# A change to a kernel

A Trainium2 kernel in raw Bass. Each change is traced through the code before it is run; then its result is given, and at the end why.

## The inputs

From the reference program:

~~~python
D_MODEL = 2048
BATCH = 1
SEQ = 256
DEPTH = 1
A_HEADS = 16
A_KV_HEADS = 4
A_HEAD_DIM = 64
A_GROUP = A_HEADS // A_KV_HEADS
WINDOW = 128
A_BLOCK = 128
A_Q_WIDTH = A_HEADS * A_HEAD_DIM
A_KV_WIDTH = A_KV_HEADS * A_HEAD_DIM
N_BUCKETS = 32
MAX_DISTANCE = 128
B_HEADS = 4
B_KEY_DIM = 128
B_VAL_DIM = 256
B_QK_WIDTH = B_HEADS * B_KEY_DIM
B_V_WIDTH = B_HEADS * B_VAL_DIM
B_GATE_RANK = 16
B_GATE_TAU = 16.0
B_CHUNK = 64
D_FF = -(-(8 * D_MODEL) // (3 * 256)) * 256
EPS = 1e-6
NEG_INF = -1e30
IN_SPLITS = (A_Q_WIDTH, A_KV_WIDTH, A_KV_WIDTH,
             B_QK_WIDTH, B_QK_WIDTH, B_V_WIDTH, B_GATE_RANK, B_V_WIDTH,
             D_MODEL, D_MODEL)
IN_WIDTH = sum(IN_SPLITS)
CHUNK = 64
Q_BLOCK = 128
CONV_WIDTH = 1024
CONV_K = 3
MLA_HEADS = 16
Q_LORA = 512
KV_LORA = 512
QK_NOPE = 128
QK_ROPE = 64
V_HEAD = 128
MLA_WIDTH = MLA_HEADS * V_HEAD
ROPE_THETA = 10000.0
MEM_TOKENS = 256
MEM_HEADS = 4
MEM_HEAD_DIM = 256
MEM_WIDTH = MEM_HEADS * MEM_HEAD_DIM
def setup_inputs(seed=0):
    out = dict(first_inputs(seed))
    for name, value in second_inputs(seed + 1).items():
        if name != "x":
            out[name + "_2"] = value
    return out
def setup_inputs(seed=0):
    import zlib
    import numpy as np
    out = dict(_drawn_inputs(seed))
    spreads = {}
    factors = {'norm_mix_g': 3.198,
     'sinks': 20.586,
     'b_gate': 3.283,
     'gla_norm_g': 7.158,
     'norm_ffn_g': 3.615,
     'norm_g_2': 4.453,
     'mla_q_norm_g_2': 39.067,
     'mla_kv_norm_g_2': 45.684,
     'mla_qn_nope_g_2': 40.134,
     'mla_qn_rope_g_2': 56.894,
     'mla_kn_nope_g_2': 42.416,
     'mla_kn_rope_g_2': 60.505,
     'mem_norm_g_2': 36.856,
     'mem_qn_g_2': 38.818,
     'mem_kn_g_2': 44.351}
    for name, (base, spread) in spreads.items():
        noise = np.random.default_rng([zlib.crc32(name.encode()), seed]).standard_normal(out[name].shape)
        drawn = base * np.exp(spread * noise) if base else spread * noise
        out[name] = __import__('jax').numpy.asarray(drawn.astype(out[name].dtype))
    for name, factor in factors.items():
        out[name] = (out[name] * factor).astype(out[name].dtype)
    return out
~~~

## The kernel

This version passes the check below. Parts that the changes do not touch are left out, as marked.

~~~python
from contextlib import ExitStack, contextmanager
import numpy as np
import concourse.bass as bass
from concourse import mybir
ALU = mybir.AluOpType
ACT = mybir.ActivationFunctionType
AX = mybir.AxisListType
F32 = mybir.dt.float32
F32R = mybir.dt.float32r
I32 = mybir.dt.int32
P = 128
S = 256
T = S // P
D = 2048
KT = D // P
CW = 512
# ... lines 17 to 24 left out
FT = FF // P
# ... lines 26 to 46 left out
GAINS = (("norm_mix_g", 16), ("norm_ffn_g", 16), ("norm_g_2", 16), ("mem_norm_g_2", 16), ("mla_q_norm_g_2", 4),
         ("mla_kv_norm_g_2", 4), ("conv_w_2", 24), ("mla_qn_nope_g_2", 1), ("mla_kn_nope_g_2", 1),
         ("mem_qn_g_2", 2), ("mem_kn_g_2", 2), ("norm_final_g", 16))
GCOL = {}
_o = 0
for _n, _w in GAINS:
    GCOL[_n] = _o
# ... lines 54 to 89 left out
class Count:
    def __init__(self):
        self.n, self.i, self.stride = 0, None, 0
    def at(self, k=0):
        v = self.n + k
        return v if self.i is None else v + self.i * self.stride
    def next(self, by=1):
        self.n += by
        return self.at()
    def rounds(self, size, k=0):
        v = (self.n + k) // size
        return v if self.i is None else v + self.i * (self.stride // size)
# ... lines 102 to 115 left out
def need(eng, sem, value):
    if isinstance(value, int) and value <= 0:
        return
    eng.wait_ge(sem, value)
class Chunk:
    def __init__(self, name, x, x0, kts, per, w, weight, col, step=0, row=0):
        self.name, self.x, self.x0, self.kts, self.per, self.w, self.row = name, x, x0, kts, per, w, row
        self.weight, self.col, self.step = weight, col, step
# ... lines 124 to 174 left out
FG = FT // 4
# ... lines 176 to 178 left out
def build(nc, ap, out, scratch):
    SEG = segments()
    ALL = [(c, k) for _, n, cs in SEG for k in range(n) for c in cs]
    with ExitStack() as ctx:
        def sb(name, shape, dt=F32):
            return ctx.enter_context(nc.sbuf_tensor(name, shape, dt))
        def sem(name):
            return ctx.enter_context(nc.semaphore(name))
# ... lines 187 to 192 left out
        xres = sb("xres", [P, T, D])
        stage = sb("stage", [P, 4, CW])
        work = sb("work", [P, 2048])
        etmp = sb("etmp", [P, T, CW])
# ... lines 197 to 204 left out
        sm = sb("sm", [P, 128])
# ... lines 206 to 209 left out
        def area(kb, nkb):
            return arena[:, int(kb * 256):int((kb + nkb) * 256)]
        bias_t = area(0, 16).rearrange("p (h k) -> p h k", h=AH)
        qaT = area(16, 8).rearrange("p (h s) -> p h s", h=8)
        kaT = area(24, 4).rearrange("p (h s) -> p h s", h=4)
        va = area(28, 2).rearrange("p (t n) -> p t n", t=T)
        qb = area(30, 4).rearrange("p (t n) -> p t n", t=T)
        kb = area(34, 4).rearrange("p (t n) -> p t n", t=T)
        vb = area(38, 8).rearrange("p (t n) -> p t n", t=T)
        ob = area(46, 8).rearrange("p (t n) -> p t n", t=T)
        loga = area(0, 4).rearrange("p (t n) -> p t n", t=T)
        qdT = area(4, 4).rearrange("p (h s) -> p h s", h=BH)
        kdT = area(8, 4).rearrange("p (h s) -> p h s", h=BH)
        state = area(12, 2).rearrange("p (b n) -> p b n", b=2)
        w_up17 = area(14, 2)
        gla_g = area(16, 1)
        att = area(17, 1).rearrange("p (t n) -> p t n", t=T)
        og = area(18, 2).rearrange("p (t n) -> p t n", t=T)
        dec = area(20, 0.0625)
        glT = area(21, 1)
        gtmp = work[:, 0:1024].rearrange("p (t n) -> p t n", t=T)
        bias_row = work[0:AH, 0:BIASW]
        onehot = work[0:NB, 512:512 + BIASW]
        rel_b = work[0:NB, 1024:1024 + AH]
        bmask = work[0:AH, 1536:1536 + BIASW]
        merged1 = area(22, 16).rearrange("p (k t n) -> p k t n", k=4, t=T)
        side1 = area(0, 16).rearrange("p (k t n) -> p k t n", k=4, t=T)
        ffT = area(0, 44).rearrange("p (k s) -> p k s", s=S)
        fin_g = area(8, 8)
        memx = area(28, 16).rearrange("p (t n) -> p t n", t=T)
        memkT = work[:].rearrange("p (h k s) -> p h k s", h=EH, k=2)
        mem_scores, mem_probs = area(38, 2), area(40, 2)
        memv = area(44, 8).rearrange("p (t n) -> p t n", t=T)
        cgt = area(0, 4).rearrange("p (t n) -> p t n", t=T)
        bgt = area(4, 4).rearrange("p (t n) -> p t n", t=T)
        vT = arena[:, 8 * 256:8 * 256 + 4 * (S + 2)].rearrange("p (k s) -> p k s", k=4)
        cvT = work[:, 0:1024]
        merged2 = area(16, 16).rearrange("p (k t n) -> p k t n", k=4, t=T)
        silz = area(32, 16).rearrange("p (k t n) -> p k t n", k=4, t=T)
        side2 = area(48, 4).rearrange("p (t n) -> p t n", t=T)
        side3 = area(0, 16).rearrange("p (k t n) -> p k t n", k=4, t=T)
        kx_mla = area(14, 2)
        rot = work[:, 12 * DN:12 * DN + 256].rearrange("p (k h n) -> p k h n", k=4, h=2)
        squares = work[:, 0:12 * DN].rearrange("p (k n) -> p k n", k=12)
        qs = area(0, 3).rearrange("p (t n) -> p t n", t=T)
        qnT = area(3, 2).rearrange("p (h s) -> p h s", h=2)
        qrT = area(5, 1)
        knT = area(7, 2).rearrange("p (h s) -> p h s", h=2)
# ... lines 258 to 263 stand in the diff
        r_half, r_square = sm[:, 114:116], sm[:, 116:118]
        r_mem, r_mem_half = sm[:, 118:120], sm[:, 120:122]
        r_two, r_two_square, r_two_square_half = sm[:, 122:124], sm[:, 124:126], sm[:, 126:128]
        def cols(x, k):
            return x[:, k] if len(x.shape) == 4 else x[:, :, k * CW:(k + 1) * CW]
        acc = [ctx.enter_context(nc.psum_tensor(f"acc{i}", [P, T, 512], F32)) for i in range(2)]
        bankt = ctx.enter_context(nc.psum_tensor("banks", [P, 4, 512], F32))
        landed = [sem(f"landed{i}") for i in range(RAW)]
        hi_done, lo_done = sem("hi_done"), sem("lo_done")
        w_used = sem("w_used")
        acc_free = [sem("acc_free0"), sem("acc_free1")]
        unit_src, unit_done, unit_free = sem("unit_src"), sem("unit_done"), sem("unit_free")
        act_req, act_done = sem("act_req"), sem("act_done")
        step = sem("step")
        astep = sem("astep")
# ... lines 279 to 284 stand in the diff
        block = ctx.enter_context(nc.Block())
        def weight_src(c, g, i):
            w = ap[c.weight]
            col = c.col if c.step == 0 else c.col + i * c.step
            v = w.rearrange("(k p) n -> p k n", p=P)[:, c.row + g * c.per:c.row + (g + 1) * c.per, :]
            return v[:, :, bass.ds(col, c.w)]
        @block.sync
        def _(sp):
            sp.dma_start(xres[:], ap["x"].rearrange("(t p) n -> p t n", p=P)).then_inc(x_in, 16)
            G = Count()
            for name, n, chunks in SEG:
                def granule(dst_size, src, shape):
                    need(sp, lo_done, G.at(1 - RAW))
                    s = G.slot(RAW)
                    dst = raw[:, s, 0:dst_size].rearrange("p (k n) -> p k n", k=shape)
                    sp.dma_start(dst, src).then_inc(landed[s], 16)
                    G.n += 1
                def body(i):
                    for c in chunks:
                        for g in range(c.grans):
                            granule(c.per * c.w, weight_src(c, g, i), c.per)
                if n <= 2:
                    for i in range(n):
                        body(i)
                else:
                    with engine_loop(sp, n, {G: sum(c.grans for c in chunks)}) as i:
                        body(i)
                if name == "kva":
                    sp.wait_ge(b_ready, 16)
                    shifted = bass.AP(scratch.tensor, P - 1, [[BIASW, P], [P * (BIASW + 1), AH], [1, 2 * P]])
                    sp.dma_start(bias_t, shifted).then_inc(b_ready, 16)
            for k in range(D // CW):
                sp.wait_ge(out_ready, k + 1)
                sp.dma_start(out.rearrange("(t p) n -> p t n", p=P)[:, :, k * CW:(k + 1) * CW],
                             xres[:, :, k * CW:(k + 1) * CW]).then_inc(stored, 16)
            sp.wait_ge(stored, 16 * (D // CW))
        @block.tensor
        def _(pe):
            G, C, U, XS = Count(), Count(), Count(), Count()
            mm = pe.matmul
            def granule(c, g, bank, first_k=0, last_k=None):
                pe.wait_ge(lo_done, G.at(1))
                s = G.slot(SPL)
                per, w = c.per, c.w
                hi = w_hi[:, s, 0:per * w].rearrange("p (k n) -> p k n", k=per)
                lo = w_lo[:, s, 0:per * w].rearrange("p (k n) -> p k n", k=per)
                for k in range(per):
# ... lines 332 to 589 left out
            for k in range(3):
                with_turn(next_one("w_out"), cols(xres, k))
            with_turn(chunks[0], cols(xres, 3), (0, 2, 4, 6))
            chunk(chunks[1])
            def ffn_pair(mem=None):
# ... lines 595 to 597 left out
                if mem is None:
                    chunk(chunks[1])
                else:
                    with_turn(chunks[1], cols(memx, mem))
# ... lines 602 to 630 left out
            def down_pass(o, part):
                for j in range(FG):
                    FS.n += 1
                    pe.wait_ge(ff_split, FS.n)
                    if part and j in (2, 3):
                        turn_quarter(cols(xres, j - 2))
                    b = 4 * ((part * FG + j) % 2)
                    end = j == FG - 1
# ... lines 639 to 655 left out
            def first_mem_gate(c):
                need(pe, acc_free[C.slot(2)], C.rounds(2))
                for g in range(c.grans):
                    if g in (0, 2, 4, 6):
                        activations()
                    if g in (2, 3):
                        turn_quarter(cols(xres, g))
# ... lines 663 to 704 left out
            def with_pair(name, at, more=None):
                c = find(name)
                need(pe, acc_free[C.slot(2)], C.rounds(2))
                for g in range(c.grans):
                    if g == at:
                        unit(turn_pair)
                        unit(turn_pair)
                        if more:
                            unit(more)
# ... lines 714 to 788 left out
        class Walk:
# ... lines 790 to 811 left out
            def some(self, n):
                self.ahead(min(n, self.head(self.next - 1, None) - self.part))
            def more(self):
                self.ahead(min(2, self.head(self.next - 1, None) - self.part))
# ... lines 816 to 852 left out
        def _(act):
# ... lines 854 to 875 left out
            def split_unit(dst, kt, gain=None):
                act.wait_ge(unit_done, W.U.at(1))
                b = W.bank()
                act.wait_ge(act_req, W.R.at(1))
                if gain is None:
                    ins = act.activation(XH[dst][:, kt:kt + 2, :].rearrange("p k s -> p (k s)"), b, ACT.Copy)
                else:
                    for k in range(2):
                        ins = act.activation(XH[dst][:, kt + k, :], b[:, k * S:(k + 1) * S], ACT.Copy,
                                             scale=gcol[:, gain + k:gain + k + 1])
                ins.then_inc(act_done, 1)
                W.R.next()
                W.U.n += 1
            def norm_split(dst, kt0, kts, gain):
                for p in range(kts // 2):
                    split_unit(dst, kt0 + 2 * p, gain + 2 * p)
            def product_and_turn(dst, gain=None):
                for k in range(4):
                    plain()
                    W.some(1)
                    for p in range(2):
                        split_unit(dst, 4 * k + 2 * p, None if gain is None else gain + 4 * k + 2 * p)
# ... lines 898 to 902 left out
            def half_tanh(dst, c):
                a = acc[W.C.slot(2)]
                half = r_half if c.name == "ffn_gate" else r_two_half if c.name in SECOND else None
                if half is None:
# ... lines 907 to 910 left out
            def evac_tanh(c):
                act.wait_ge(act_req, W.R.at(1))
                half_tanh(etmp[:], c).then_inc(act_done, 1)
# ... lines 914 to 921 left out
            def gated(*into):
                for dst in into or (None,):
                    W.split_next()
                    if dst is None:
# ... lines 926 to 929 left out
                    W.more()
            def softmax(heads, width, x=work):
                for h in range(heads):
                    act.wait_ge(act_req, W.R.at(1))
                    w, o = width(h)
                    act.activation(x[:, o:o + w], x[:, o:o + w], ACT.Exp, bias=sm[:, 16 + h:17 + h],
                                          accum_out=sm[:, 24 + h:25 + h]).then_inc(act_done, 1)
# ... lines 937 to 947 left out
            norm_split("A", 0, KT, GCOL["norm_mix_g"])
# ... lines 949 to 963 left out
            for g in range(AKV):
# ... lines 965 to 976 left out
                split_unit("B", 2 * g)
# ... lines 978 to 1015 left out
            for h in range(BH):
# ... lines 1017 to 1020 left out
                split_unit("B", 8 + 2 * h)
# ... lines 1022 to 1026 left out
            product_and_turn("B", GCOL["norm_ffn_g"])
            def ffn_pass(units=2, mem=None):
                gated()
                skip_units(units)
                plain()
                if mem is not None:
                    for kt in (4 * mem, 4 * mem + 2):
                        split_unit("A", kt, GCOL["mem_norm_g_2"] + kt)
            n = FF // CW
            ffn_pass(0)
            act.dma_start(memx, ap["mem_2"].rearrange("(t p) n -> p t n", p=P)).then_inc(mem_in, 16)
            for k in range(4):
                ffn_pass(mem=k)
            with engine_loop(act, (n - 7) // 2, {W.G: 32, W.E: 32, W.C: 4, W.R: 2, W.U: 4}):
                ffn_pass()
                ffn_pass()
            W.next += 2 * (n - 9)
            ffn_pass()
            ffn_pass()
            skip_units(2)
            plain()
            skip_units(2)
            plain()
            skip_units(2)
            plain()
            def hidden_split(j):
                act.wait_ge(act_req, W.R.at(1))
                if j == FG + 4:
                    act.dma_start(fin_g, ap["norm_final_g"].rearrange("(a n) -> a n", a=1).to_broadcast([P, D])).then_inc(fin_in, 16)
                b, o = 4 * (j % 2), 4 * (j % FG)
                for k in range(4):
                    ins = act.activation(XH["B"][:, b + k, :], ffT[:, o + k, :], ACT.Copy)
                ins.then_inc(act_done, 1)
                W.R.next()
            hidden_split(0)
            plain()
            for j in range(1, FG):
                hidden_split(j)
                W.ahead(4)
            hidden_split(FG)
            W.split_next()
            W.E.n += FT
            for j in range(FG + 1, 2 * FG):
                hidden_split(j)
                W.ahead(4)
                if j in (FG + 2, FG + 3):
                    for kt in (4 * (j - FG - 2), 4 * (j - FG - 2) + 2):
                        split_unit("A", kt, GCOL["norm_final_g"] + kt)
            W.split_next()
# ... lines 1076 to 1083 stand in the diff
                W.split_next()
                done_chunk()
                W.background(2)
                W.back(2)
                for hh in range(2):
                    W.back(2)
                    W.back(2)
                    softmax(2, lambda t: (256, t * 256), mem_scores)
                    W.back(1)
                    W.back(1)
                    W.back(1)
                    skip_units(4)
                    split_unit("B", 8 + 4 * h2 + 2 * hh)
                W.back_end()
            plain(4)
            def conv_split(h):
                for p in range(2):
                    act.wait_ge(act_req, W.R.at(1))
                    kt = 4 * h + 2 * p
                    act.activation(XH["B"][:, kt:kt + 2, :].rearrange("p k s -> p (k s)"), cvT[:, p * 512:(p + 1) * 512],
                                   ACT.Copy).then_inc(act_done, 1)
                    W.R.next()
                    skip_units(1)
            W.split_next()
            W.split_next()
            skip_units(T)
            W.E.n += (CQ_HEAD // 2) + 1
            plain()
            W.more()
            for p in range(2):
                split_unit("B", 8 + 2 * p, GCOL["mla_q_norm_g_2"] + 2 * p)
            plain()
            W.more()
            for p in range(2):
                split_unit("B", 12 + 2 * p, GCOL["mla_kv_norm_g_2"] + 2 * p)
            skip_units(1)
            for h in range(2):
                plain()
                if h == 1:
                    W.more()
                    conv_split(0)
                plain(2)
                skip_units(2)
                gated()
            mla_cc = next(cc for nm, _, cc in SEG if nm == "mla")
            def mla_pair(pr, turn=False):
                o = (0, 3, 7, 10)[pr]
# ... lines 1131 to 1159 left out
            for p in range(KT // 2):
                W.back(GM_BACK[p])
                split_unit("B", 2 * p)
# ... lines 1163 to 1167 left out
        def _(dve):
# ... lines 1169 to 1182 left out
            TT, TS, STT, CP = dve.tensor_tensor, dve.tensor_scalar, dve.scalar_tensor_tensor, dve.tensor_copy
            def ttr(o, a, b, acc_):
                return dve.tensor_tensor_reduce(out=o, in0=a, in1=b, scale=1.0, scalar=0.0, op0=ALU.mult, op1=ALU.add,
                                                accum_out=acc_)
            def rsqrt(n, dim):
# ... lines 1188 to 1192 left out
                for _ in range(3):
                    TT(q, y, y, ALU.mult).then_inc(step, 1)
# ... lines 1195 to 1199 left out
            def row_rstd(x, w):
                nq = w // CW
                for t in range(T):
                    for q in range(nq):
                        v = x[:, t, q * CW:(q + 1) * CW]
                        ttr(etmp[:, q % 2, :], v, v, sm[:, 4 + t * nq + q:5 + t * nq + q]).then_inc(step, 1)
# ... lines 1206 to 1215 left out
            def row_part(x, k):
                for t in range(T):
                    v = x[:, t, k * CW:(k + 1) * CW]
                    ins = ttr(etmp[:, t, :], v, v, sm[:, 4 + 4 * t + k:5 + 4 * t + k])
# ... lines 1220 to 1225 left out
            def turn_and_split(dst, kt0, kts, gain, fill, back=()):
                n, lag = kts // 2, 2
                for p in range(n + lag):
# ... lines 1229 to 1234 left out
                    if p >= lag:
                        low_part(dst, kt0 + 2 * (p - lag), None if gain is None else gain + 2 * (p - lag), asked=not back)
# ... lines 1237 to 1239 left out
            def low_part(dst, kt, gain=None, asked=False):
# ... lines 1241 to 1246 left out
                if gain is None:
                    TT(lo[:, kt:kt + 2, :].rearrange("p k s -> p (k s)"), b,
# ... lines 1249 to 1266 left out
            def turned_quarter(dst, k, gain=None, meanwhile=None):
# ... lines 1268 to 1271 left out
                W.some(1)
                if meanwhile:
                    meanwhile()
                for p in range(2):
                    kt = 4 * k + 2 * p
                    low_part(dst, kt, None if gain is None else gain + kt, asked=True)
# ... lines 1278 to 1306 left out
            def take_sigmoid():
                W.split_next()
                leave_gate(this())
                W.more()
            def take_silu(dst, c=None):
                if c is None:
# ... lines 1313 to 1315 left out
                W.more()
                STT(dst, etmp[:], 1.0, a[:], ALU.add, ALU.mult).then_inc(acc_free[W.C.slot(2, -1)], 1)
# ... lines 1318 to 1326 left out
            def take_add_times(dst, side):
# ... lines 1328 to 1334 left out
                TT(dst, dst, side, ALU.add).then_inc(step, 1)
# ... lines 1336 to 1343 left out
            def take(c):
# ... lines 1345 to 1351 left out
                if c.name in GATED:
# ... lines 1353 to 1355 left out
                    STT(into, etmp[:], 1.0, a[:], ALU.add, ALU.mult).then_inc(acc_free[W.C.slot(2, -1)], 1)
                elif c.name == "conv_out":
# ... lines 1358 to 1361 left out
                    TT(total, total, side, ALU.add).then_inc(step, 1)
# ... lines 1363 to 1378 left out
            two = gcol[:, GCOL["norm_final_g"]:GCOL["norm_final_g"] + KT]
            TT(two, two, gcol[:, GCOL["norm_g_2"]:GCOL["norm_g_2"] + KT], ALU.mult).then_inc(step, 1)
# ... lines 1381 to 1383 left out
            norm_split("A", 0, KT, GCOL["norm_mix_g"], xres[:], D)
# ... lines 1385 to 1433 left out
            for j in range(2):
# ... lines 1435 to 1439 left out
                for t in range(T):
                    for half in range(2):
                        slot = W.U.slot(4, first + 2 * t + half)
                        if first and t == 1 and half == 1:
                            dve.wait_ge(b_in, 16 * 3)
                            dve.wait_ge(unit_done, W.U.at(1))
                            TT(bias_row, W.bank()[0:AH, 0:BIASW], bmask, ALU.add).then_inc(unit_free, 1)
# ... lines 1447 to 1478 left out
            for g in range(AKV):
                for b in range(T):
# ... lines 1481 to 1489 left out
                    for u in range(2):
                        dve.wait_ge(unit_done, W.U.at(1))
                        bt = bias_t[:, AG * g:AG * (g + 1), 256 - nk:256].rearrange("p (a b) k -> p b a k", b=2)[:, u]
                        TT(work[:, u * 2 * nk:(u + 1) * 2 * nk].rearrange("p (h k) -> p h k", h=2),
# ... lines 1494 to 1501 left out
                    TT(m4, m4, sk, ALU.max).then_inc(step, 1)
                    dve.wait_ge(step, V.next())
                    TT(e4, sk, m4, ALU.subtract).then_inc(step, 1)
# ... lines 1505 to 1515 left out
                    TT(sm[:, 24:28], sm[:, 24:28], sm[:, 32:36], ALU.add).then_inc(step, 1)
# ... lines 1517 to 1530 left out
                    TT(y.rearrange("p (a b n) -> p a b n", a=2, b=2), W.bank()[:, 0:256].rearrange("p (a b n) -> p a b n", a=2, b=2),
# ... lines 1532 to 1554 left out
            for t in range(T):
# ... lines 1556 to 1564 left out
                TT(loga[:, t, :], loga[:, t, :], gtmp[:, t, :], ALU.subtract).then_inc(step, 1)
# ... lines 1566 to 1568 left out
            for t in range(T):
# ... lines 1570 to 1581 left out
                TT(kd_slot, kb[:, t, :], gtmp[:, 1, :], ALU.mult).then_inc(step, 1)
# ... lines 1583 to 1587 left out
                TT(kb[:, t, :], kb[:, t, :], gtmp[:, 0, :], ALU.mult).then_inc(unit_free, 1)
# ... lines 1589 to 1607 left out
            for h in range(BH):
# ... lines 1609 to 1622 left out
                        CP(state[:, 1, :], W.bank()[:, 0:BV]).then_inc(unit_free, 1)
                        dve.wait_ge(unit_free, W.U.next())
                    else:
                        STT(state[:, (n + 1) % 2, :], state[:, n % 2, :], dec[:, h * 4 + n:h * 4 + n + 1],
                                 W.bank()[:, 0:BV], ALU.mult, ALU.add).then_inc(unit_free, 1)
                        dve.wait_ge(unit_free, W.U.next())
                def take_out(t, h=h):
                    dve.sem_inc(unit_src, 1)
                    SRC.n += 1
                    W.back(1 if t == 0 else 3)
                    dve.wait_ge(unit_done, W.U.at(1))
                    CP(og[:, t, :], W.bank()[:, 0:BV]).then_inc(unit_free, 1)
                    dve.wait_ge(unit_free, W.U.next())
                    ttr(etmp[:, 0, 0:BV], og[:, t, :], og[:, t, :], sm[:, t:t + 1]).then_inc(step, 1)
                    dve.wait_ge(step, V.next())
                new_state(0)
                take_out(0)
                new_state(1)
                new_state(2)
                take_out(1)
                rsqrt(2, BV)
                for t in range(T):
                    STT(og[:, t, :], og[:, t, :], sm[:, 2 + t:3 + t], gla_g, ALU.mult, ALU.mult).then_inc(step, 1)
                    dve.wait_ge(step, V.next())
                TT(W.slot().rearrange("p (t n) -> p t n", t=T), og, ob[:, :, h * BV:(h + 1) * BV], ALU.mult).then_inc(unit_src, 1)
                dve.wait_ge(unit_src, SRC.next())
                low_part("B", 8 + 2 * h)
            activations()
            W.back_end()
            take_sigmoid()
            take_times(cols(merged1, 3))
            for k in range(4):
                take_sigmoid()
            product_and_turn("A", merged1, side1)
            for k in range(4):
                take_add(cols(xres, k))
                turned_quarter("B", k, GCOL["norm_ffn_g"], meanwhile=lambda: row_part(xres, k))
            row_end()
            TS(r_half, sm[:, 2:4], 0.5, None, ALU.mult).then_inc(step, 1)
            dve.wait_ge(step, V.next())
            TT(r_square, sm[:, 2:4], r_half, ALU.mult).then_inc(step, 1)
            dve.wait_ge(step, V.next())
            hid = work[:, 0:1024].rearrange("p (t n) -> p t n", t=T)
            gate_c, up_c = next(cc for nm, _, cc in SEG if nm == "ffn_up")
            def take_hidden(i):
                for p in range(2):
                    dve.wait_ge(unit_done, W.U.at(1))
# ... lines 1670 to 1681 stand in the diff
                W.split_next()
                dve.wait_ge(w_used, W.E.next(up_c.grans))
                a = acc[W.C.slot(2)]
                W.C.next()
                for t in range(T):
                    ins = STT(hid[:, t, :], a[:, t, :], r_square[:, t:t + 1], hid[:, t, :], ALU.mult, ALU.mult)
                ins.then_inc(acc_free[W.C.slot(2, -1)], 1)
                dve.wait_ge(acc_free[W.C.slot(2, -1)], W.C.rounds(2, 1))
                if mem is not None:
                    for kt in (4 * mem, 4 * mem + 2):
                        low_part("A", kt, GCOL["mem_norm_g_2"] + kt, asked=True)
                    activations()
                for p in range(2):
                    CP(stage[:, W.U.slot(4, p), :].rearrange("p (t n) -> p t n", t=T), hid[:, :, p * 256:(p + 1) * 256]).then_inc(unit_src, 1)
                    dve.wait_ge(unit_src, SRC.next())
                if mem is not None:
                    row_part(memx, mem)
            n = FF // CW
            ffn_pass(0, True)
            dve.wait_ge(mem_in, 16)
            for k in range(4):
                ffn_pass(k + 1, mem=k)
            row_end()
            CP(r_mem, sm[:, 2:4]).then_inc(step, 1)
            dve.wait_ge(step, V.next())
            TS(r_mem_half, r_mem, 0.5, None, ALU.mult).then_inc(step, 1)
            dve.wait_ge(step, V.next())
            with engine_loop(dve, (n - 7) // 2, {W.G: 32, W.E: 32, W.C: 4, W.U: 4, W.R: 2, SRC: 4, REQ: 2}) as i:
                ffn_pass(i * 2 + 5)
                ffn_pass(i * 2 + 6)
            W.next += 2 * (n - 9)
            ffn_pass(n - 2)
            ffn_pass(n - 1)
            W.more()
            take_hidden(n - 1)
            def head_norms(x, n, dim, w):
                for t in range(T):
                    for h in range(n):
                        v = x[:, t, h * w:h * w + dim]
                        ins = ttr(etmp[:, t, h * dim:(h + 1) * dim], v, v, sm[:, t * n + h:t * n + h + 1])
                ins.then_inc(step, 1)
                dve.wait_ge(step, V.next())
            def turn_keys(j):
                for hh in range(2):
                    dve.wait_ge(unit_done, W.U.at(1))
                    b = W.bank()
                    for k in range(2):
                        g = GCOL["mem_kn_g_2"] + k
# ... lines 1730 to 1741 left out
            for j in range(2):
                take_scaled(kx, r_mem)
                stage_keys()
                W.more()
                turn_keys(j)
            take_scaled(cols(memv, 0), r_mem_half)
            def hidden_split(j):
                if j >= 2:
                    dve.wait_ge(w_used, W.G.at(-4))
                ask_high()
                dve.wait_ge(act_done, W.R.next())
                b, o = 4 * (j % 2), 4 * (j % FG)
                for k in range(4):
                    ins = TT(XL["B"][:, b + k, :], ffT[:, o + k, :], XH["B"][:, b + k, :].bitcast(F32), ALU.subtract)
                ins.then_inc(step, 1)
                dve.wait_ge(step, V.next())
                tell(ff_split)
            def square_parts(k):
                g = fin_g[:, k * CW:(k + 1) * CW]
                for t in range(T):
                    v = xres[:, t, k * CW:(k + 1) * CW]
                    ttr(etmp[:, 0, :], v, v, sm[:, 4 + 4 * t + k:5 + 4 * t + k])
                    TT(etmp[:, 1, :], v, g, ALU.mult).then_inc(step, 1)
                    dve.wait_ge(step, V.next())
                    ttr(etmp[:, 0, :], etmp[:, 1, :], etmp[:, 1, :], sm[:, 12 + 4 * t + k:13 + 4 * t + k]).then_inc(step, 1)
                    dve.wait_ge(step, V.next())
            hidden_split(0)
            take_scaled(cols(memv, 1), r_mem_half)
            for j in range(1, FG):
                hidden_split(j)
                W.ahead(4)
            hidden_split(FG)
            W.split_next()
            dve.wait_ge(w_used, W.E.next(FT))
            for t in range(T):
                x = xres[:, t, 0:2 * CW].rearrange("p (q n) -> p q n", q=2)
                ins = TT(x, bankt[:, 2 * t:2 * t + 2, :], x, ALU.add)
            ins.then_inc(step, 1)
            dve.wait_ge(step, V.next())
            for p in range(4):
                dve.sem_inc(unit_src, 1)
                SRC.n += 1
            for j in range(FG + 1, 2 * FG):
                hidden_split(j)
                W.ahead(4)
                if j in (FG + 2, FG + 3):
                    for kt in (4 * (j - FG - 2), 4 * (j - FG - 2) + 2):
                        low_part("A", kt, GCOL["norm_final_g"] + kt)
                    activations()
# ... lines 1791 to 1796 stand in the diff
                TT(cols(xres, k), a[:], cols(xres, k), ALU.add).then_inc(acc_free[W.C.slot(2, -1)], 1)
                dve.wait_ge(acc_free[W.C.slot(2, -1)], W.C.rounds(2, 1))
                for p in range(2):
                    dve.sem_inc(unit_src, 1)
                    SRC.n += 1
                    ask_high()
            dve.wait_ge(part_done, 1)
            add_part(2)
            W.split_next()
            dve.wait_ge(w_used, W.E.next(FT))
            add_part(3)
            W.some(1)
            for k in (2, 3):
                for kt in (4 * k, 4 * k + 2):
                    low_part("A", kt, GCOL["norm_final_g"] + kt, asked=True)
# ... lines 1812 to 1818 stand in the diff
            dve.wait_ge(step, V.next())
            dve.tensor_reduce(sm[:, 0:2], sm[:, 12:20].rearrange("p (t q) -> p t q", t=T), AX.X, ALU.add).then_inc(step, 1)
            dve.wait_ge(step, V.next())
            for _ in range(2):
                TT(sm[:, 0:2], sm[:, 0:2], r_final, ALU.mult).then_inc(step, 1)
                dve.wait_ge(step, V.next())
            rsqrt(2, D)
            TT(r_two, sm[:, 2:4], r_final, ALU.mult).then_inc(step, 1)
            dve.wait_ge(step, V.next())
            TS(r_two_half, r_two, 0.5, None, ALU.mult).then_inc(step, 1)
            dve.wait_ge(step, V.next())
            TT(r_two_square, r_two, r_two, ALU.mult).then_inc(step, 1)
            dve.wait_ge(step, V.next())
            TS(r_two_square_half, r_two_square, 0.5, None, ALU.mult).then_inc(step, 1)
            dve.wait_ge(step, V.next())
            for h2 in range(2):
                take_silu(ezs)
                W.split_next()
                dve.wait_ge(w_used, W.E.next(this().grans))
                a = acc[W.C.slot(2)]
                W.C.next()
                qx = area(0, 4).rearrange("p (t n) -> p t n", t=T)
                scaled(qx, a, r_two).then_inc(acc_free[W.C.slot(2, -1)], 1)
                dve.wait_ge(acc_free[W.C.slot(2, -1)], W.C.rounds(2, 1))
                head_norms(qx, 2, ED, ED)
                W.background(2)
                W.back(2)
                rsqrt(4, ED)
                for t in range(T):
                    for hh in range(2):
                        TS(qx[:, t, hh * ED:(hh + 1) * ED], qx[:, t, hh * ED:(hh + 1) * ED], sm[:, 4 + 2 * t + hh:5 + 2 * t + hh], None, ALU.mult).then_inc(step, 1)
                        dve.wait_ge(step, V.next())
                for hh in range(2):
                    CP(W.slot().rearrange("p (t n) -> p t n", t=T), qx[:, :, hh * ED:(hh + 1) * ED]).then_inc(unit_src, 1)
                    dve.wait_ge(unit_src, SRC.next())
                    W.back(2)
                    dve.wait_ge(unit_done, W.U.at(1))
                    b = W.bank()
                    for k in range(2):
                        ins = TS(eqT[:, k, :], b[:, k * S:(k + 1) * S], gcol[:, GCOL["mem_qn_g_2"] + k:GCOL["mem_qn_g_2"] + k + 1], None, ALU.mult)
                    ins.then_inc(unit_free, 1)
                    dve.wait_ge(unit_free, W.U.next())
                    dve.sem_inc(unit_src, 1)
                    SRC.n += 1
                    W.back(2)
                    dve.wait_ge(unit_done, W.U.at(1))
                    TS(mem_scores, W.bank(), float(ED) ** -0.5, None, ALU.mult).then_inc(unit_free, 1)
# ... lines 1866 to 1879 left out
                    TT(sm[:, 24:26], sm[:, 24:26], r_two, ALU.mult).then_inc(step, 1)
# ... lines 1881 to 1901 left out
            for k in range(4):
                take_times(cols(merged2, k))
                for t in range(T):
                    v = xres[:, t, k * CW:(k + 1) * CW]
                    ins = STT(v, v, r_final[:, t:t + 1], fin_g[:, k * CW:(k + 1) * CW], ALU.mult, ALU.mult)
            ins.then_inc(step, 1)
            dve.wait_ge(step, V.next())
            def conv_split(h):
                for p in range(2):
                    y = cvT[:, p * 512:(p + 1) * 512]
                    dve.wait_ge(unit_done, W.U.at(1))
                    TT(y, W.bank(), y, ALU.mult).then_inc(act_req, 1)
# ... lines 1914 to 1916 left out
                    TT(XL["B"][:, kt:kt + 2, :].rearrange("p k s -> p (k s)"), y,
# ... lines 1918 to 1925 left out
            def conv_half(h):
                take_scaled(cgt, r_two_square_half)
                if h == 1:
                    W.more()
# ... lines 1930 to 1934 left out
                TT(cgt, a[:], cgt, ALU.mult).then_inc(acc_free[W.C.slot(2, -1)], 1)
# ... lines 1936 to 1942 left out
                for j in range(CONVK):
                    for kt in range(4):
                        g = GCOL["conv_w_2"] + 8 * j + 4 * h + kt
# ... lines 1946 to 1954 left out
                W.more()
                STT(etmp[:], etmp[:], 1.0, a[:], ALU.add, ALU.mult).then_inc(acc_free[W.C.slot(2, -1)], 1)
                dve.wait_ge(acc_free[W.C.slot(2, -1)], W.C.rounds(2, 1))
                TT(bgt, bgt, etmp[:], ALU.mult).then_inc(step, 1)
                dve.wait_ge(step, V.next())
                stage_pair(bgt)
            def stage_normed(x):
                row_rstd(x, LORA)
                for p in range(2):
                    s = stage[:, W.U.slot(4, p), :].rearrange("p (t n) -> p t n", t=T)
                    for t in range(T):
                        ins = TS(s[:, t, :], x[:, t, p * 256:(p + 1) * 256], sm[:, 2 + t:3 + t], None, ALU.mult)
                    ins.then_inc(unit_src, 1)
                    dve.wait_ge(unit_src, SRC.next())
            def rotate(dst, x, n):
                r = rot[:, :, 0:n, :]
                for t in range(T):
                    a, b, si, co = x[:, t, :, 0:32], x[:, t, :, 32:64], csb(t, 0, n), csb(t, 1, n)
                    TT(dst[:, t, :, 0:32], a, co, ALU.mult)
                    TT(r[:, 2 * t], b, si, ALU.mult)
                    TT(dst[:, t, :, 32:64], b, co, ALU.mult)
                    ins = TT(r[:, 2 * t + 1], a, si, ALU.mult)
                ins.then_inc(step, 1)
                dve.wait_ge(step, V.next())
                for t in range(T):
                    TT(dst[:, t, :, 0:32], dst[:, t, :, 0:32], r[:, 2 * t], ALU.subtract)
                    ins = TT(dst[:, t, :, 32:64], dst[:, t, :, 32:64], r[:, 2 * t + 1], ALU.add)
                ins.then_inc(step, 1)
                dve.wait_ge(step, V.next())
            def csb(t, k, n):
                v = cs[:, t, k, :]
                return v.unsqueeze(1).to_broadcast([P, n, 32]) if n > 1 else v.unsqueeze(1)
            kr = work[:, 0:128].rearrange("p (t n) -> p t n", t=T)
            for t in range(T):
                dve.sem_inc(unit_src, 1)
                SRC.n += 1
            W.split_next()
            W.split_next()
            W.split_next()
            dve.wait_ge(w_used, W.E.next(KT // 2 + 1))
            a = acc[W.C.slot(2)]
            W.C.next()
            scaled(cgt, a, r_two).then_inc(acc_free[W.C.slot(2, -1)], 1)
            dve.wait_ge(acc_free[W.C.slot(2, -1)], W.C.rounds(2, 1))
            for t in range(T):
                dve.wait_ge(unit_done, W.U.at(1))
                TS(kr[:, t, :], W.bank()[:, 0:DR], r_two[:, t:t + 1], None, ALU.mult).then_inc(unit_free, 1)
                dve.wait_ge(unit_free, W.U.next())
            stage_normed(cgt)
# ... lines 2004 to 2009 stand in the diff
            rsqrt(2, DR)
            for t in range(T):
                STT(kr[:, t, :], kr[:, t, :], sm[:, 2 + t:3 + t], rope_g[:, 1, :], ALU.mult, ALU.mult).then_inc(step, 1)
                dve.wait_ge(step, V.next())
            twice = stage[:, W.U.slot(4, 2), 0:256].rearrange("p (t h n) -> p t h n", t=T, h=2)
            rotate(twice[:, :, 0:1, :], kr.unsqueeze(2), 1)
            CP(twice[:, :, 1, :], twice[:, :, 0, :]).then_inc(step, 1)
            dve.wait_ge(step, V.next())
            take_scaled(bgt, r_two)
            stage_normed(bgt)
            dve.sem_inc(unit_src, 1)
            SRC.n += 1
            W.more()
            for p in range(2):
                low_part("B", 12 + 2 * p, GCOL["mla_kv_norm_g_2"] + 2 * p)
            activations()
            dve.wait_ge(unit_done, W.U.at(1))
            CP(krT, W.bank()[:, 0:S]).then_inc(unit_free, 1)
            dve.wait_ge(unit_free, W.U.next())
            for h in range(2):
                conv_half(h)
            mla_cc = next(cc for nm, _, cc in SEG if nm == "mla")
            def mla_pair(i, pr, uq, ukv, *others):
                ks = MLA_BACK[pr % 2]
                turn = i == 0 and pr == 0
                if pr == 0:
                    W.ahead(2 if turn else 4)
                dve.wait_ge(w_used, W.E.next(uq.grans))
                a = acc[W.C.slot(2)]
                W.C.next()
                CP(qs, a[:, :, 0:384]).then_inc(acc_free[W.C.slot(2, -1)], 1)
                dve.wait_ge(acc_free[W.C.slot(2, -1)], W.C.rounds(2, 1))
                W.background(len(others), False, 2)
                dve.wait_ge(w_used, W.E.next(ukv.grans))
                a = acc[W.C.slot(2)]
                W.C.next()
                kv4 = a[:].rearrange("p t (h n) -> p t h n", h=2)
                TS(kvv.rearrange("p t (h n) -> p t h n", h=2), kv4[:, :, :, DN:256], 0.5, None, ALU.mult).then_inc(step, 1)
                dve.wait_ge(step, V.next())
                kx = kx_mla.rearrange("p (t h n) -> p t h n", t=T, h=2)
                CP(kx, kv4[:, :, :, 0:DN]).then_inc(acc_free[W.C.slot(2, -1)], 1)
                dve.wait_ge(acc_free[W.C.slot(2, -1)], W.C.rounds(2, 1))
                if turn:
                    conv_split(1)
                    activations()
                j = i * 2 + pr // 2
# ... lines 2056 to 2058 left out
                for t in range(T):
                    for h in range(2):
                        for q, (x, n, o) in enumerate(((qs[:, t, h * 192:h * 192 + DN], DN, 0),
                                                       (qs[:, t, h * 192 + DN:(h + 1) * 192], DR, 4), (kx[:, t, h, :], DN, 8))):
                            k = 6 * t + 3 * h + q
                            ins = ttr(squares[:, k, 0:n], x, x, sm[:, o + 2 * t + h:o + 2 * t + h + 1])
# ... lines 2065 to 2094 left out
                TS(qnT, W.bank().rearrange("p (h s) -> p h s", h=2), gcol[:, GCOL["mla_qn_nope_g_2"]:GCOL["mla_qn_nope_g_2"] + 1],
# ... lines 2096 to 2101 left out
                TS(knT, W.bank().rearrange("p (h s) -> p h s", h=2), gcol[:, GCOL["mla_kn_nope_g_2"]:GCOL["mla_kn_nope_g_2"] + 1],
# ... lines 2103 to 2137 left out
                TT(four, four, r_two.unsqueeze(1).to_broadcast([P, 2, T]), ALU.mult).then_inc(step, 1)
# ... lines 2139 to 2174 left out
            for k in range(4):
                take_add(cols(xres, k))
                tell(out_ready)
_FLAT = ("norm_mix_g", "sinks", "b_gate", "gla_norm_g", "norm_ffn_g", "norm_final_g", "norm_g_2", "conv_w_2",
# ... lines 2179 to 2197 left out
~~~

## The check

Each version is built for the chip and then run in the instruction-level simulator with its race detector on. The run must end, and the outputs must be finite and agree with the reference within bounds. A version can fail by a data race, a semaphore race, a deadlock, NaN or inf, wrong values, a read of memory that it has not written, or a refusal by the build. The simulator fills memory that was never written with NaN and refuses most reads of bytes that still belong to an earlier tile.

## Change 1, to the kernel above

~~~diff
--- before.py
+++ after.py
@@ -258,6 +258,8 @@
         kvv = area(9, 2).rearrange("p (t n) -> p t n", t=T)
         rop = area(11, 1.5).rearrange("p (b n) -> p b n", b=3)
         krT = area(13, 1)
+        fin_sq = area(4, 4)
+        squared = area(16, 8).rearrange("p (k t n) -> p k t n", k=2, t=T)
         ezs = area(32, 4).rearrange("p (t n) -> p t n", t=T)
         eqT = area(36, 2).rearrange("p (k s) -> p k s", k=2)
         r_final, r_two_half = sm[:, 108:110], sm[:, 112:114]
@@ -279,6 +281,7 @@
         x_in, c_in, g_in, small_in = sem("x_in"), sem("c_in"), sem("g_in"), sem("small_in")
         b_in, b_row, b_ready = sem("b_in"), sem("b_row"), sem("b_ready")
         gla_in, mem_in, fin_in = sem("gla_in"), sem("mem_in"), sem("fin_in")
+        squares_done = sem("squares_done")
         x_split, ff_split, part_done = sem("x_split"), sem("ff_split"), sem("part_done")
         stored = sem("stored")
         out_ready = sem("out_ready")
@@ -1076,8 +1079,14 @@
             W.E.n += FT
             W.C.n += 2
             W.some(1)
-            for kt in range(8, KT, 2):
-                split_unit("A", kt, GCOL["norm_final_g"] + kt)
+            for k in (2, 3):
+                for kt in (4 * k, 4 * k + 2):
+                    split_unit("A", kt, GCOL["norm_final_g"] + kt)
+                for t in range(T):
+                    ins = act.activation(squared[:, k - 2, t, :], xres[:, t, k * CW:(k + 1) * CW], ACT.Square,
+                                         accum_out=sm[:, 4 + 4 * t + k:5 + 4 * t + k])
+                ins.then_inc(squares_done, 1)
+                W.some(1)
             places += [cols(merged2, k) for k in range(4)]
             for h2 in range(2):
                 gated()
@@ -1670,12 +1679,14 @@
                     CP(ffT[:, bass.ds(i * 4 + 2 * p, 2), :], W.bank().rearrange("p (k s) -> p k s", k=2)).then_inc(unit_free, 1)
                     dve.wait_ge(unit_free, W.U.next())
             def ffn_pass(i, first=False, mem=None):
+                if mem is not None:
+                    for p in range(2):
+                        dve.sem_inc(unit_src, 1)
+                        SRC.n += 1
                 W.split_next()
                 take_silu(hid, gate_c)
                 if mem is not None:
                     for p in range(2):
-                        dve.sem_inc(unit_src, 1)
-                        SRC.n += 1
                         ask_high()
                 if not first:
                     take_hidden(i - 1)
@@ -1791,6 +1802,9 @@
                 if j in (FG + 7, FG + 8):
                     dve.wait_ge(fin_in, 16)
                     square_parts(j - FG - 7)
+                if j == FG + 9:
+                    TT(fin_sq, fin_g[:, 2 * CW:], fin_g[:, 2 * CW:], ALU.mult).then_inc(step, 1)
+                    dve.wait_ge(step, V.next())
             def add_part(k):
                 a = acc[W.C.slot(2)]
                 W.C.next()
@@ -1812,7 +1826,12 @@
                 activations()
             for k in (2, 3):
                 W.some(1)
-                square_parts(k)
+                dve.wait_ge(squares_done, k - 1)
+                for t in range(T):
+                    ins = ttr(squared[:, k - 2, t, :], squared[:, k - 2, t, :], fin_sq[:, (k - 2) * CW:(k - 1) * CW],
+                              sm[:, 12 + 4 * t + k:13 + 4 * t + k])
+            ins.then_inc(step, 1)
+            dve.wait_ge(step, V.next())
             W.some(1)
             row_end()
             CP(r_final, sm[:, 2:4]).then_inc(step, 1)
@@ -2004,6 +2023,7 @@
             W.more()
             for p in range(2):
                 low_part("B", 8 + 2 * p, GCOL["mla_q_norm_g_2"] + 2 * p)
+            W.more()
             for t in range(T):
                 ttr(etmp[:, 1, 0:DR], kr[:, t, :], kr[:, t, :], sm[:, t:t + 1]).then_inc(step, 1)
                 dve.wait_ge(step, V.next())
~~~

### Trace

1. The hunks, in order.
- Names: `fin_sq = area(4, 4)` (arena columns 1024..2047) and `squared = area(16, 8)` (columns 4096..6143, viewed [P, 2, 2, 512]).
- Semaphore: `squares_done`.
- ACT: the four `split_unit("A", ...)` calls for kt 8..14 are regrouped by k. Each group gains two `ACT.Square` with `accum_out` into `sm` columns 4+4t+k, one increment of `squares_done`, and one `W.some(1)`.
- DVE `ffn_pass`: the two `unit_src` increments for memx move ahead of `W.split_next()`; `ask_high()` stays.
- DVE, j == FG+9: `fin_sq` is written from `fin_g[:, 2 * CW:]`.
- DVE: `square_parts(k)` for k = 2, 3 becomes a wait on `squares_done` and two `ttr`, with one `step` increment after the loop.
- DVE: one more `W.more()` after the q-norm `low_part` pair.

2. Sizes. FF = ceil(16384/768)·256 = 5632, so FT = 44 and FG = 11. `ffT` is 44 tiles of 256 columns, tile n at area n. `hidden_split(j)` reads tiles 4(j%11)..+3. `fin_sq` is tiles 4..7 (j%11 = 1), `fin_g` is tiles 8..15 (j%11 = 2, 3), `squared` is tiles 16..23 (j%11 = 4, 5). The three areas are disjoint. `fin_sq` holds 1024 columns, as does `fin_g[:, 1024:]`; each `squared[:, k-2, t, :]` is [P, 512] against a 512-column slice of `fin_sq`. Shapes agree.

3. Does `fin_sq` overwrite hidden tiles still needed? It is written at j = 20, and the loop runs 12..21, so the statement executes. Tiles 4..7 are last read at j = 12: by ACT, whose `act_done` DVE has waited for, and by DVE itself, closed by `dve.wait_ge(step, V.next())`. PE reads the XH/XL copies, not `ffT`. The source `fin_g` was awaited with `dve.wait_ge(fin_in, 16)` at j = 18. The write is fenced by its own `step` wait before any later read.

4. Does `squared` overwrite live tiles? Tiles 16..23 are last read at j = 15 and 16. ACT's `hidden_split(21)` waits on `act_req`, which DVE raises only after its step wait for j = 20, so both engines have left those tiles. An older tenant, `merged1`, belongs to an earlier phase. The next named tenant is `merged2`, area 16..31, and `places +=` adds it only after the squares. Its first background use follows ACT's first `gated()` in the h2 loop. That gate is served by DVE's `take_silu(ezs)`, after DVE's last `ttr` was fenced by `dve.wait_ge(step, V.next())`. The request inside `take_silu` is partly left out; `evac_tanh` shows the wait `act.wait_ge(act_req, W.R.at(1))`. Printed lines give no overlap.

5. Does ACT read `xres` quarters 2 and 3 before DVE has added to them? `add_part(k)` ends its TT with an `acc_free` increment, waits on it, then does two `unit_src` increments and two `ask_high()`. ACT's `split_unit` for kt = 4k and 4k+2 each consume one `act_req`, so both requests of `add_part(2)` precede Square k = 2, and those of `add_part(3)` precede Square k = 3. The count cannot be met early: act_req is consumed one for one, and the j = 13, 14 `low_part` calls without `asked` raise their own. PE's transposes only read `xres`. DVE's next write, `STT(v, v, r_final...)`, comes long after `squares_done` was awaited. Ordered in both directions.

6. Values and the `sm` columns. Square fills columns 6, 10 (k = 2) and 7, 11 (k = 3). DVE's `square_parts(0)` and `(1)` use 4, 8, 5, 9 and 12, 16, 13, 17. The new `ttr` fill 14, 18, 15, 19 with the sum of x²·g², which equals the old sum of (x·g)². Columns 4..11 and 12..19 are therefore all written before the reductions. The in-place `ttr` reads and writes the same elements at the same positions, and the replaced squares are not needed again. `accum_out` is used the same way in `softmax`. The Trainium skill's ScalarE page says the accumulator output adds the fp32 results along the free dimension, which is the needed sum.

7. Increments. Per k the last of two Squares increments `squares_done`; ACT is strict FIFO, and the t = 0 Square precedes it in that queue. DVE waits for 1 at k = 2 and 2 at k = 3; no other line increments it. On DVE the single `step` increment sits on the last of four `ttr`, and one `V.next()` matches it, so the step count does not drift. VectorE too is strict FIFO, and the last `ttr` covers the earlier ones before `row_end()` reads `sm`.

8. Can the added `W.some(1)` calls on ACT lock the split pipeline? ACT now runs: some, splits k = 2, squares, some, splits k = 3, squares, some. DVE runs: some, low parts k = 2 and 3, some, wait squares 1, some, wait squares 2, some. DVE's first some needs ACT's first, which precedes everything. DVE's low parts k = 3 need ACT's second granule, issued after the k = 2 splits. If that granule needs a slot that PE frees behind the activations of k = 2, DVE supplies those from finished k = 2 splits, without k = 3. DVE's third some needs ACT's third, which follows Square k = 3 and depends on nothing later from DVE. The fourth is met by the `split_next` in `gated()`. Ring sizes RAW and SPL and the body of `head` are left out, but no printed dependence goes backwards.

9. The `ffn_pass` move. For mem = 0 the increments follow `dve.wait_ge(mem_in, 16)`, so memx is present. Does the order of sources change? The previous pass ended with two CP increments, each awaited by `SRC.next()`. The memx pair came next before and comes next now; the following CPs remain later. Nothing printed between, `take_silu(hid, gate_c)` included, increments or waits on `unit_src`; part of its body is left out. `SRC.n` advances together with the increments. Stage slots come from `W.U`, which is not moved. ACT still needs `act_req`, raised where it was. PE only may begin the transpose earlier, of data no engine is writing: `row_part(memx, ...)` reads it.

10. The extra `W.more()` on DVE splits up to two granules that the `split_next` of `take_scaled(bgt, r_two)` was to split anyway. Does ACT supply their high halves? After its `split_unit("B", 8 + 2 * p)` pair ACT goes to `plain()`, then on, needing nothing from DVE's kr work. Between the new call and the old place DVE does `ttr`, `rsqrt`, `STT`, `rotate` and `CP`, which release no other engine. So a wait there is the same wait, met earlier. The pair of `low_part` that frees the transpose banks is already done.

11. Legality. Square reads SBUF F32 and writes SBUF F32; DVE operands are whole-partition SBUF slices starting at partition 0, so no quadrant mismatch arises. No new space is allocated, and one semaphore is added.

12. Weighing. No fault was found on the printed lines. The riskiest new access is ACT's read of `xres` quarters and its write to recycled `ffT` space. The first is closed by `act.wait_ge(act_req, W.R.at(1))` in `split_unit`, the second by the same wait in `hidden_split`, and the return trip by `dve.wait_ge(squares_done, k - 1)`. The remaining doubt is the hidden `Walk` code. The forecast is that the version passes.

Verdict before the run: it passes the check (chance of passing: 82 in 100).

### Result

The version passed the check.

## Why change 1 passed

A near version failed with a data race:

~~~text
RaceCondition: Single-core race (core 0)
WRITE(etmp) without proper synchronization with prior op WRITE(etmp) which is DVE instruction #1212, but this WRITE is only synchronized with DVE instructions through #1210.
Prior Instruction I-19728 : DVE TENSOR_TENSOR_REDUCE wait:S[squares_done]>=1 out=[dt.float32@etmp_set:[[1024, 128], [1, 512]], dt.float32@sm_set+14:[[128, 128], [1, 1]]] in=[dt.float32@arena_set+4096:[[13824, 128], [1, 512]], dt.float32@arena_set+1024:[[13824, 128], [1, 512]], 0, 1] isa_opcode=174 verify=True op_name=TENSOR_TENSOR_REDUCE rd1_en=True subdim=0 shape=CustomDveShape.TTSS imm2=0.0 row=1 perf_max=0 stateful=False 
[cut]
~~~

From that version to this one:

~~~diff
--- before.py
+++ after.py
@@ -1829,5 +1829,5 @@
                 dve.wait_ge(squares_done, k - 1)
                 for t in range(T):
-                    ins = ttr(etmp[:, t, :], squared[:, k - 2, t, :], fin_sq[:, (k - 2) * CW:(k - 1) * CW],
+                    ins = ttr(squared[:, k - 2, t, :], squared[:, k - 2, t, :], fin_sq[:, (k - 2) * CW:(k - 1) * CW],
                               sm[:, 12 + 4 * t + k:13 + 4 * t + k])
             ins.then_inc(step, 1)
~~~

The riskiest place is the new DVE loop for k = 2 and 3: four `ttr` calls with a single `ins.then_inc(step, 1)` and wait after the loop. Nothing printed between them waits for an earlier `ttr`; in particular `dve.wait_ge(squares_done, k - 1)` waits on ACT only. So no two of the four may write the same bytes.

They do not: each writes `squared[:, k - 2, t, :]`, a different 512-column block for each (k, t), and its own `sm` column (14, 18, 15, 19). ACT's earlier write of each block is ordered by `squares_done`.

The near version wrote `etmp[:, t, :]` instead, so k = 3 reused the bytes of k = 2. Its message names a prior write with `squares_done>=1`, `sm_set+14` and arena input +4096: k = 2, t = 0, instruction #1212. The later write was ordered only through #1210. It is likely the k = 3, t = 0 `ttr`; the cut message does not name it.

The removed `square_parts(k)` reused `etmp` safely, because a `step` increment and wait followed each reuse.

The rule, that a repeated DVE write to the same bytes needs synchronization with the earlier write, comes from the message. The Trainium skill says a same-engine read after a write needs a semaphore.

The trace in hindsight. Step 6 came nearest: it noted that the in-place `ttr` has matching positions, and gave four distinct `sm` columns. No step asked whether the four unfenced `ttr` outputs overlap one another, which is what the near version got wrong. Step 7 covered the single `step` increment only for counting and for `row_end()`.



Step 5's statement that the j = 13, 14 `low_part` calls raise their own requests, step 7's that no other line increments `squares_done`, step 8's account of the split pipeline and step 9's order inside `take_silu` rest partly on left-out bodies. The pass settles those doubts for the simulator; a chip run is not run.

To carry over. When a change replaces individually fenced DVE calls by several sharing one increment after the loop, list each call's output, scratch included, and check that no two overlap without a wait for the earlier call, or an explicit drain, between them.
